# A change to a kernel

A Trainium2 kernel in Tile for eight cores. Each change is traced through the code before it is run; then its result is given, and at the end why.

## The inputs

From the reference program:

~~~python
D_MODEL = 1024
BATCH = 1
SEQ = 512
DEPTH = 1
MIX_WIDTH = D_MODEL
HEAD_DIM = 64
A_WIDTH = D_MODEL // 4
B_WIDTH = D_MODEL // 2
C_WIDTH = D_MODEL // 4
A_HEADS = A_WIDTH // HEAD_DIM
B_HEADS = B_WIDTH // HEAD_DIM
C_GROUPS = C_WIDTH // HEAD_DIM
IN_COLS = 2 * A_WIDTH + 3 * B_WIDTH + 2 * C_WIDTH
CHUNK = 128
MOBA_BLOCK = 256
MOBA_TOPK = 3
Q_BLK = 64
CONV_WIDTH = 31
MEM_LEN = 256
X_HEADS = 4
X_HEAD_DIM = D_MODEL // X_HEADS
D_FF = 4 * D_MODEL
EPS = 1e-6
kernel_name = "hymba_style_gmlp_moba_conformer_hybrid"
_drawn_inputs = setup_float32
def setup_float32(seed: int = 0) -> dict:
    key = jax.random.key(0)
    ks = jax.random.split(key, 24)
    f32 = jnp.float32
    L = DEPTH
    def nrm(k, shape, scale):
        return jax.random.normal(k, shape, f32) * scale
    def gain(k, shape):
        return 1.0 + 0.05 * jax.random.normal(k, shape, f32)
    return {
        "x": nrm(ks[0], (BATCH, SEQ, D_MODEL), 1.0),
        "mem": nrm(ks[1], (BATCH, MEM_LEN, D_MODEL), 1.0),
        "pre_mix_g": gain(ks[2], (L, D_MODEL)),
        "w_in": nrm(ks[3], (L, D_MODEL, IN_COLS), D_MODEL ** -0.5),
        "gate_ln_g": gain(ks[4], (L, A_WIDTH)),
        "gate_ln_b": nrm(ks[5], (L, A_WIDTH), 0.02),
        "w_s": nrm(ks[6], (L, A_HEADS, CHUNK, CHUNK), CHUNK ** -0.5),
        "b_s": nrm(ks[7], (L, A_HEADS, CHUNK), 0.02),
        "w_dw": nrm(ks[8], (L, CONV_WIDTH, C_WIDTH), CONV_WIDTH ** -0.5),
        "b_dw": nrm(ks[9], (L, C_WIDTH), 0.02),
        "conv_gn_g": gain(ks[10], (L, C_WIDTH)),
        "conv_gn_b": nrm(ks[11], (L, C_WIDTH), 0.02),
        "w_out": nrm(ks[12], (L, MIX_WIDTH, D_MODEL), MIX_WIDTH ** -0.5),
        "post_mix_g": gain(ks[13], (L, D_MODEL)),
        "pre_x_g": gain(ks[14], (L, D_MODEL)),
        "mem_g": gain(ks[15], (L, D_MODEL)),
        "w_xq": nrm(ks[16], (L, D_MODEL, D_MODEL), D_MODEL ** -0.5),
        "w_xkv": nrm(ks[17], (L, D_MODEL, 2 * D_MODEL), D_MODEL ** -0.5),
        "w_xo": nrm(ks[18], (L, D_MODEL, D_MODEL), D_MODEL ** -0.5),
        "post_x_g": gain(ks[19], (L, D_MODEL)),
        "pre_ffn_g": gain(ks[20], (L, D_MODEL)),
        "w_ff1": nrm(ks[21], (L, D_MODEL, D_FF), D_MODEL ** -0.5),
        "w_ff2": nrm(ks[22], (L, D_FF, D_MODEL), D_FF ** -0.5),
        "post_ffn_g": gain(ks[23], (L, D_MODEL)),
    }
def setup_float32(seed=0):
    import zlib
    import numpy as np
    out = dict(_drawn_inputs(seed))
    spreads = {}
    factors = {'gate_ln_g': 3.277, 'gate_ln_b': 6.839, 'b_s': 5.301, 'b_dw': 2.715, 'conv_gn_b': 5.599}
    for name, (base, spread) in spreads.items():
        noise = np.random.default_rng([zlib.crc32(name.encode()), seed]).standard_normal(out[name].shape)
        drawn = base * np.exp(spread * noise) if base else spread * noise
        out[name] = __import__('jax').numpy.asarray(drawn.astype(out[name].dtype))
    for name, factor in factors.items():
        out[name] = (out[name] * factor).astype(out[name].dtype)
    return out
def setup_inputs():
    return {k: jnp.asarray(v).astype(jnp.bfloat16) for k, v in setup_float32(0).items()}
~~~

## The kernel

This version passes the check below. Parts that the changes do not touch are left out, as marked.

~~~python
import numpy as np
import ml_dtypes
from concourse import bass, mybir
AXES = ("core_a", "core_b", "hbm")
G8 = [list(range(8))]
NEG = -1.0e30
EPS = 1e-6
def input_shard_spec():
    return {
        "w_ff1": (None, None, AXES),
        "w_ff2": (None, AXES, None),
    }
def _consts():
    bf = ml_dtypes.bfloat16
    i = np.arange(128)
    eye = np.eye(128)
    mask_q = np.where(i[None, :] <= i[:, None], 0.0, NEG)
    mask_k = np.where(i[:, None] <= i[None, :], 0.0, NEG)
    ones = np.ones((128, 128))
    blk64 = (i[:, None] // 64 == i[None, :] // 64) / 64.0
    blk8 = (i[:, None] // 8 == i[None, :] // 8) / 1024.0
    tril = (i[:, None] <= i[None, :]).astype(np.float64)
# ... lines 23 to 28 left out
    for m in range(3):
        sele[32 + m, 16 + m] = 1.0
    cen = np.eye(64) - 1.0 / 64
    ca = np.concatenate([eye, ones], axis=1).astype(bf)
    cb = np.concatenate([mask_q, mask_k, blk64, blk8, tril, sel], axis=1).astype(bf)
    kaug = np.zeros((8, 2, 512))
    perm = np.zeros((8, 128, 128))
    t = np.arange(512)
    for h in range(8):
# ... lines 38 to 41 left out
        for m in range(64):
            src = m if par == 0 else (m + 32) % 64
            perm[h, [src, 64 + src], 64 + m] = 1.0
            perm[h, [src, 64 + src], 0:64] = cen[m]
    return ca, cb, kaug.astype(bf), perm.astype(bf), sele[:, 0:32].astype(bf)
def kernel(tc, ins, outs):
    nc = tc.nc
    bf = mybir.dt.bfloat16
    f32 = mybir.dt.float32
    AL = mybir.AluOpType
    AF = mybir.ActivationFunctionType
    ET = mybir.EngineType
    X = mybir.AxisListType.X
    V, S, T, P, Y = nc.vector, nc.scalar, nc.tensor, nc.gpsimd, nc.sync
    ds = bass.ds
    ca_np, cb_np, kaug_np, perm_np, sele_np = _consts()
    c_ca = nc.inline_tensor(ca_np, name="c_ca")
# ... lines 59 to 64 left out
    def gate(later, earlier):
        tc.add_manual_dep(later.ins, earlier.ins.name,
                          mybir.DependencyInfo(mybir.DependencyClass.Sync, mybir.DependencyReason.DATA), reason="load order")
    with tc.sbuf_pool(name="sb", bufs=1) as sb, tc.sbuf_pool(name="wk", bufs=2) as wk, \
            tc.psum_pool(name="ps", bufs=1) as ps:
        def t(shape, dt, name):
            return sb.tile(shape, dt, name=name)
        def bank(name, shape=None):
            return ps.tile(shape or [128, 512], f32, tag="p", bufs=7, name=name)
        bsa = t([128, 8, 24], f32, "bsa")
        yall = t([128, 8, 64], bf, "yall")
        mT = t([128, 256, 8], bf, "mT")
        kv = t([128, 8, 512], bf, "kv")
# ... lines 78 to 82 left out
        with tc.manual_schedule(engines={ET.PE, ET.Activation, ET.DVE, ET.SP, ET.Pool}), \
                tc.collective(replica_groups=G8, shared_outs=[b[:] for b in landing], sems=len(landing)) as cc:
            def exchange(dst, dst_ap, src_ap, **kw):
                j = next(n for n, b in enumerate(landing) if b is dst)
                inc = cc.remote_dma_broadcast_einops(dst_ap, src_ap, remote_sem=cc.sems[j], **kw)
                cc.wait_inc(cc.sems[j], inc, acquire=[dst[:]])
            ca = t([128, 2, 128], bf, "ca")
            eye, ones = ca[:, 0, :], ca[:, 1, :]
            xt = [t([128, 1024], bf, f"x{i}") for i in range(4)]
            vecs = t([128, 128], bf, "vecs")
            cvec = t([128, 128], bf, "cvec")
# ... lines 94 to 106 left out
            for i in (1, 3):
                S.dma_start(out=xt[i][:], in_=x_d[128 * i:128 * i + 128, :])
            S.preload_act_table_set("natural_log_exp_and_others")
            vec0 = t([8, 128], bf, "vec0")
            Y.dma_start(out=xt[0][:], in_=x_d[0:128, :])
            Y.dma_start(out=vec0[:], in_=ins["pre_mix_g"][0].rearrange("(k p) -> k p", p=128))
            Y.dma_start(out=xt[2][:], in_=x_d[256:384, :])
            pid = nc.sync.partition_id()
            grp = pid // 2
            wva = t([128, 8, 128], bf, "wva")
            Y.dma_start(out=wva[:, :, 0:64], in_=w_in[:, :, ds(pid * 64 + 1536, 64)])
            Y.dma_start(out=wva[:, :, 64:96], in_=w_in[:, :, ds(pid * 32 + 256, 32)])
            Y.dma_start(out=wva[:, :, 96:128], in_=w_in[:, :, ds(pid * 32, 32)])
            wag = t([128, 8, 128], bf, "wag")
            Y.dma_start(out=wag[:, :, 0:64], in_=w_in[:, :, ds(grp * 64 + 2048, 64)])
            Y.dma_start(out=wag[:, :, 64:128], in_=w_in[:, :, ds(grp * 64 + 2304, 64)])
            memo = t([32, 1024], bf, "memo")
            Y.dma_start(out=memo[:], in_=ins["mem"][0][ds(pid * 32, 32), :])
            wqk = t([128, 8, 128], bf, "wqk")
            Y.dma_start(out=wqk[:, :, 0:64], in_=w_in[:, :, ds(pid * 64 + 512, 64)])
            Y.dma_start(out=wqk[:, :, 64:128], in_=w_in[:, :, ds(pid * 64 + 1024, 64)])
            cb = t([128, 6, 128], bf, "cb")
            mask_q, mask_k, blk64, blk8, tril, sel = [cb[:, j, :] for j in range(6)]
            sele = t([128, 32], bf, "sele")
            Y.dma_start(out=cb[:].rearrange("p a b -> p (a b)"), in_=c_cb[:, :])
            qT = t([66, 512], bf, "qT")
            kT = t([66, 512], bf, "kT")
            V.memset(qT[64:66, :], 1.0)
            Y.dma_start(out=kT[64:66, :], in_=c_kaug[ds(pid, 1), :, :].rearrange("a p t -> (a p) t"))
            wkv = t([128, 8, 256], bf, "wkv")
            w_xkv = ins["w_xkv"][0].rearrange("(k p) c -> p k c", p=128)
            Y.dma_start(out=wkv[:, :, 0:128], in_=w_xkv[:, :, ds(pid * 128, 128)])
            Y.dma_start(out=wkv[:, :, 128:256], in_=w_xkv[:, :, ds(pid * 128 + 1024, 128)])
            bs = t([1, 128], bf, "bs")
            Y.dma_start(out=bs[:], in_=ins["b_s"][0][ds(grp, 1), :])
            lng = t([128, 32], bf, "lng")
            lnb = t([128, 32], bf, "lnb")
            Y.dma_start(out=lng[:], in_=ins["gate_ln_g"][0:1, ds(pid * 32, 32)].broadcast_to([128, 32]))
            Y.dma_start(out=lnb[:], in_=ins["gate_ln_b"][0:1, ds(pid * 32, 32)].broadcast_to([128, 32]))
            gmr = t([32, 1024], bf, "gmr")
            Y.dma_start(out=gmr[:], in_=ins["mem_g"][0:1, :].broadcast_to([32, 1024]))
            memg = t([32, 1024], bf, "memg")
            xown = t([64, 1024], bf, "xown")
            Y.dma_start(out=xown[:], in_=x_d[ds(pid * 64, 64), :])
            qid = P.partition_id()
            qgrp = qid // 2
            perm = t([128, 128], bf, "perm")
            P.dma_start(out=cvec[0:31, 0:64], in_=ins["w_dw"][0][:, ds(qgrp * 64, 64)])
            P.dma_start(out=cvec[0:30, 64:128], in_=ins["w_dw"][0][1:31, ds(qgrp * 64, 64)])
            for n, name in enumerate(["b_dw", "conv_gn_g", "conv_gn_b"]):
                P.dma_start(out=cvec[32 + n:33 + n, 0:64], in_=ins[name][0:1, ds(qgrp * 64, 64)])
            P.dma_start(out=perm[:], in_=c_perm[ds(qid, 1), :, :].rearrange("a p t -> (a p) t"))
            P.dma_start(out=sele[:], in_=c_sele[:, :])
            ws = t([128, 128], bf, "ws")
            P.dma_start(out=ws[:], in_=ins["w_s"][0][ds(qgrp, 1), :, :].rearrange("a p t -> (a p) t"))
            wms = [ps.tile([128, 512], f32, tag="w", bufs=1, name="wm")]
            def heat(n):
                for _ in range(n):
                    T.matmul(wms[-1][:], lhsT=warm[:, 0:128], rhs=warm[:], start=True, stop=True)
            heat(8)
            hT = t([128, 8, 512], bf, "hT")
            ss = [t([128, 2], f32, f"ss{i}") for i in range(2)]
            dgr = [t([128, 128], bf, f"dgr{i}") for i in range(4)]
            gmix = t([128, 8], f32, "gmix")
            gp0 = bank("gp0", [128, 8])
            T.matmul(gp0[:], lhsT=vec0[:], rhs=eye[0:8, 0:8], start=True, stop=True)
            heat(3)
            def x_stat(i):
                junk = wk.tile([128, 1024], bf, name="junk")
                acc = ss[i // 2][:, i % 2:i % 2 + 1]
                if i % 2 == 0:
                    V.scalar_tensor_tensor(junk[:], xt[i][:], 2.0 ** -10, xt[i][:], op0=AL.mult, op1=AL.mult, accum_out=acc)
                else:
                    S.activation(junk[:], xt[i][:], AF.Square, scale=1.0 / 32, accum_out=acc)
            def x_rstd(j):
                S.activation(ss[j][:], ss[j][:], AF.Ln, bias=EPS)
                S.activation(ss[j][:], ss[j][:], AF.Exp, scale=-0.5)
                for i in range(2):
                    V.tensor_scalar(dgr[2 * j + i][:], eye, ss[j][:, i:i + 1], None, op0=AL.mult)
            tr = {}
            def x_tr(i):
                pa, pb = bank("tr0"), bank("tr1")
                for k in range(8):
                    T.matmul((pa if k < 4 else pb)[:, 128 * (k % 4):128 * (k % 4) + 128], lhsT=xt[i][:, 128 * k:128 * k + 128],
                             rhs=dgr[i][:], start=(k % 4 == 0), stop=(k % 4 == 3), skip_group_check=True)
                tr[i] = pa, pb
            def x_out(i, h, by, ks=range(4)):
                c = slice(128 * i, 128 * i + 128)
                p = tr[i][h]
                if by is S:
                    for k in ks:
                        S.activation(hT[:, 4 * h + k, c], p[:, 128 * k:128 * k + 128], AF.Copy, scale=gmix[:, 4 * h + k:4 * h + k + 1])
                elif by is P:
                    S.activation(hT[:, 4 * h:4 * h + 4, c], p[:].rearrange("p (k t) -> p k t", k=4), AF.Copy)
# ... lines 201 to 207 left out
            def va_mm(i):
                if not vab:
                    vab.append(bank("va"))
                for k in range(8):
                    T.matmul(vab[0][:, 128 * i:128 * i + 128], lhsT=hT[:, k, 128 * i:128 * i + 128], rhs=wva[:, k, :],
                             start=(i == 0 and k == 0), stop=(i == 3 and k == 7), skip_group_check=True)
            ag = []
            th = t([64, 2, 256], f32, "th")
            def ag_mm(h):
                ag.append(bank("ag", [128, 256]))
                for k in range(8):
                    T.matmul(ag[h][:], lhsT=wag[:, k, :], rhs=hT[:, k, 256 * h:256 * h + 256], start=(k == 0), stop=(k == 7))
            def gated(h):
                c = 256 * h
                V.scalar_tensor_tensor(y2[0:64, 32 + c:288 + c], th[:, h, :], 1.0, ag[h][0:64, :], op0=AL.add, op1=AL.mult)
                V.tensor_copy(y2[64:128, 31 + c:287 + c], y2[0:64, 32 + c:288 + c])
# ... lines 224 to 229 left out
            x_tr(0)
            heat(1)
            x_tr(1)
            x_out(0, 1, P)
            x_out(0, 0, V)
            x_rstd(1)
            x_out(1, 1, P)
            heat(2)
            x_out(1, 0, V)
            x_tr(2)
# ... lines 240 to 265 left out
            mjunk = wk.tile([128, 1024], bf, name="junk")
            S.activation(mjunk[0:32, :], memo[:], AF.Square, scale=1.0 / 32, accum_out=mss[:])
            vu = t([128, 4, 64], bf, "vu")
            S.activation(vu[:], va3[:, :, 64:128], AF.Gelu)
            S.activation(vaug[:, :, 0:64], va3[:, :, 0:64], AF.Copy)
            S.preload_act_table_set("natural_log_exp_and_others")
            bst = t([128, 4, 6], f32, "bst")
            for i in range(4):
                last_bn = V.bn_stats(bst[:, i, :], vu[:, i, 0:32])
            exchange(bsa, bsa[:], bst[:].rearrange("p a b -> p (a b)"), repeat="R p f -> S p R f")
            P.tensor_tensor(memg[:], memo[:], gmr[:], op=AL.mult)
            for n, name in enumerate(["pre_mix_g", "post_mix_g", "pre_x_g", "mem_g", "post_x_g", "pre_ffn_g", "post_ffn_g"]):
                P.dma_start(out=vecs[8 * n:8 * n + 8, :], in_=ins[name][0].rearrange("(k p) -> k p", p=128))
            wo = t([128, 8, 1024], bf, "wo")
            w_out = ins["w_out"][0]
            wob = w_out[256:768, :].rearrange("(r p) c -> p r c", p=64)
            woa = w_out[0:256, :].rearrange("(r p) c -> p r c", p=32)
            woc = w_out[768:1024, :].rearrange("(r p) c -> p r c", p=32)
            def load_wo(h):
                rr = slice(4 * h, 4 * h + 4)
                return [Y.dma_start(out=dst, in_=src)
                        for dst, src in ((wo[0:64, rr], wob[:, rr]), (wo[64:96, rr], woa[:, rr]), (wo[96:128, rr], woc[:, rr]))]
            load_wo(0)
            gate(Y.dma_start(out=wo[0:64, 4:8], in_=wob[:, 4:8]), last_bn)
            wxq = t([128, 8, 1024], bf, "wxq")
            w_xq = ins["w_xq"][0].rearrange("(k p) c -> p k c", p=128)
            qp = []
            def qk_mm(h):
                qp.append([bank("qp", [128, 256]) for j in range(2)])
                for k in range(8):
                    for j in range(2):
                        T.matmul(qp[h][j][64 * j:64 * j + 64, :], lhsT=wqk[:, k, 64 * j:64 * j + 64], rhs=hT[:, k, 256 * h:256 * h + 256],
                                 start=(k == 0), stop=(k == 7), tile_position=(0, 64 * j))
            def qk_out(h):
                c = slice(256 * h, 256 * h + 256)
                V.tensor_copy(kT[0:64, c], qp[h][1][64:128, :])
                if h == 0:
                    V.tensor_copy(qT[0:64, c], qp[h][0][0:64, :])
                else:
                    S.activation(qT[0:64, c], qp[h][0][0:64, :], AF.Copy)
            yT = t([128, 512], bf, "yT")
            att = {}
            def att_s(i):
                c = slice(128 * i, 128 * i + 128)
                n = 128 * (i + 1)
                sp = bank("sp")
                T.matmul(sp[:, 0:n], lhsT=qT[:, c], rhs=kT[:, 0:n], start=True, stop=False, skip_group_check=True)
                T.matmul(sp[:, c], lhsT=eye, rhs=mask_q, start=False, stop=True, skip_group_check=True)
                mx = t([128, 1], f32, f"mx{i}")
                V.reduce_max(mx[:], sp[:, 0:n], axis=X)
                dg = t([128, 128], bf, f"dg{i}")
                V.tensor_scalar(dg[:], eye, mx[:], -1.0, op0=AL.mult, op1=AL.mult)
                att[i] = dg
            def att_t(i):
                c = slice(128 * i, 128 * i + 128)
                n = 128 * (i + 1)
                dg = att[i]
                tp = bank("tp")
                for j in range(i + 1):
                    T.matmul(tp[:, 128 * j:128 * j + 128], lhsT=kT[:, 128 * j:128 * j + 128], rhs=qT[:, c], start=(j == 0), stop=False,
                             skip_group_check=True)
                T.matmul(tp[:, c], lhsT=eye, rhs=mask_k, start=False, stop=False, skip_group_check=True)
                T.matmul(tp[:, 0:n].rearrange("p (j q) -> p j q", q=128), lhsT=ones, rhs=dg[:].unsqueeze(1).broadcast_to([128, i + 1, 128]),
                         start=False, stop=True, skip_group_check=True)
                pT = t([128, 512], bf, f"pT{i}")
                S.activation(pT[:, 0:n], tp[:, 0:n], AF.Exp, scale=0.125)
                att[i] = pT
            def att_v(i, out, first, last):
                pT = att[i]
                for j in range(i + 1):
                    T.matmul(out, lhsT=vaug[:, j, :], rhs=pT[:, 128 * j:128 * j + 128], start=(first and j == 0), stop=(last and j == i),
                             skip_group_check=True)
            cv = ps.tile([128, 256], f32, tag="w", bufs=1, name="cv")
            def conv(lo, hi):
                for m in range(lo, hi):
                    for hf in range(2):
                        T.matmul(cv[64 * hf:64 * hf + 64, :] if m < 16 else cv[64 * hf:64 * hf + 64, :].rearrange("p (a t) -> p a t", a=2),
                                 lhsT=cw[:, m, :], start=(m == 0), stop=(m == 16), tile_position=(0, 64 * hf),
                                 rhs=y2[:, 256 * hf + 2 * m + 2:256 * hf + 2 * m + 258] if m < 16 else
                                 ones.unsqueeze(1).broadcast_to([128, 2, 128]))
            qk_mm(0)
# ... lines 347 to 349 left out
            for hf in range(2):
                T.matmul(small[64 * hf:64 * hf + 64, 0:2], lhsT=perm[:, 64:128], rhs=wcb[:], start=True, stop=True,
                         tile_position=(0, 64 * hf), skip_group_check=True)
            gnc = t([128, 2], f32, "gnc")
            V.tensor_copy(gnc[:], small[:, 0:2])
            qk_out(1)
            conv(0, 6)
            S.activation(mss[:], mss[:], AF.Ln, bias=EPS)
            S.activation(mss[:], mss[:], AF.Exp, scale=-0.5)
            dm = t([32, 32], bf, "dm")
            V.tensor_scalar(dm[:], eye[0:32, 0:32], mss[:], None, op0=AL.mult)
            att_s(0)
            att_s(1)
            conv(6, 10)
            mv = t([128, 4, 2], f32, "mv")
            bsa4 = bsa[:].rearrange("p r (i s) -> p i r s", i=4)
            for n in range(4):
                V.bn_aggr(mv[:, n, :], bsa4[:, n])
            rsa = t([128, 4], f32, "rsa")
            S.activation(rsa[:], mv[:, :, 1], AF.Ln, bias=EPS)
            S.activation(rsa[:], rsa[:], AF.Exp, scale=-0.5)
            utp = bank("utp", [32, 512])
            for i in range(4):
                T.matmul(utp[:, 128 * i:128 * i + 128], lhsT=vu[:, i, 32:64], rhs=eye, start=(i == 0), stop=(i == 3), skip_group_check=True)
            uT = t([32, 512], f32, "uT")
            S.activation(uT[:], utp[:], AF.Copy)
            att_s(2)
            att_s(3)
            conv(10, 17)
            sqc = t([128, 256], bf, "sqc")
            S.activation(sqc[:], cv[:], AF.Square)
            att_t(0)
            mp = bank("mp", [128, 8, 32])
            for k in range(8):
                T.matmul(mp[:, k, :], lhsT=memg[:, 128 * k:128 * k + 128], rhs=dm[:], start=(k == 0), stop=(k == 7), skip_group_check=True)
            mo = t([128, 32, 8], bf, "mo")
            last_m = S.activation(mo[:].rearrange("p t k -> p k t"), mp[:], AF.Copy)
            exchange(mT, mT[:].rearrange("p (r t) k -> p r (t k)", r=8), mo[:].rearrange("p t k -> p (t k)"), repeat="R p f -> S p R f")
            Y.dma_start(out=wo[64:96, 4:8], in_=woa[:, 4:8])
            Y.dma_start(out=wo[96:128, 4:8], in_=woc[:, 4:8])
            gate(Y.dma_start(out=wxq[:, 0:2], in_=w_xq[:, 0:2]), last_m)
            Y.dma_start(out=wxq[:, 2:4], in_=w_xq[:, 2:4])
            att_t(1)
            wps = bank("wps", [128, 128])
            T.matmul(wps[:], lhsT=ws[:], rhs=eye, start=True, stop=True)
            wsT = t([128, 128], bf, "wsT")
            vr = bank("vr", [128, 256])
            T.matmul(vr[:], lhsT=blk64, rhs=sqc[:], start=True, stop=True)
            rsc = t([128, 256], f32, "rsc")
            S.activation(rsc[:], vr[:], AF.Ln, bias=EPS)
            S.activation(rsc[:], rsc[:], AF.Exp, scale=-0.5)
# ... lines 401 to 417 left out
            T.matmul(mxp[:].rearrange("p (i t) -> p i t", i=4), lhsT=ones[0:1, 0:32], rhs=bs[:].unsqueeze(1).broadcast_to([1, 4, 128]),
                     start=True, stop=False, skip_group_check=True)
            for i in range(4):
                T.matmul(mxp[:, 128 * i:128 * i + 128], lhsT=vlb[:, i, :], rhs=wsT[:], start=False, stop=(i == 3), skip_group_check=True)
            att_v(2, op3[0][:, 256:384], False, True)
            op3.append(bank("op", [128, 128]))
# ... lines 424 to 428 left out
            S.activation(lr012[:], op3[0][64:128, :], AF.Ln)
            S.activation(lr012[:], lr012[:], AF.Exp, scale=-1.0)
            lr3 = t([64, 128], f32, "lr3")
            S.activation(lr3[:], op3[1][64:128, :], AF.Ln)
            S.activation(lr3[:], lr3[:], AF.Exp, scale=-1.0)
            V.tensor_tensor(yT[64:96, :], mxp[:], uT[:], op=AL.mult)
            V.scalar_tensor_tensor(yT[96:128, 0:256], xc[0:32, :], gnc[0:32, 1:2], zc[0:32, :], op0=AL.add, op1=AL.mult)
            V.scalar_tensor_tensor(yT[96:128, 256:512], xc[64:96, :], gnc[64:96, 1:2], zc[64:96, :], op0=AL.add, op1=AL.mult)
            kvs = t([128, 512], bf, "kvs")
            kp = bank("kp", [128, 256])
            for k in range(8):
                T.matmul(kp[:], lhsT=wkv[:, k, 0:128], rhs=mT[:, :, k], start=(k == 0), stop=(k == 7))
            vp = bank("vp", [128, 256])
            for j in range(2):
                for k in range(8):
                    T.matmul(vp[:, 128 * j:128 * j + 128], lhsT=mT[:, 128 * j:128 * j + 128, k], rhs=wkv[:, k, 128:256],
                             start=(j == 0 and k == 0), stop=(j == 1 and k == 7), skip_group_check=True)
            late_y = V.tensor_tensor(yT[0:64, 0:384], op3[0][0:64, :], lr012[:], op=AL.mult)
            last_y = V.tensor_tensor(yT[0:64, 384:512], op3[1][0:64, :], lr3[:], op=AL.mult)
            wms.append(ps.tile([128, 512], f32, tag="w", bufs=1, name="wm"))
            exchange(yall, yall[:], yT[:], rearrange="R p (S t) -> S p R t")
            gate(Y.dma_start(out=wxq[:, 4:8], in_=w_xq[:, 4:8]), late_y)
            gps = bank("gps", [128, 64])
            T.matmul(gps[:], lhsT=vecs[:], rhs=eye[:, 0:64], start=True, stop=True)
            gc = t([128, 64], f32, "gc")
            V.tensor_copy(gc[:], gps[:])
            g_pm, g_px, _, g_pox, g_pf = [gc[:, 8 * n:8 * n + 8] for n in range(1, 6)]
            g3p = bank("g3p", [128, 128])
            T.matmul(g3p[:], lhsT=sel, rhs=vecs[:], start=True, stop=True)
            g3 = t([128, 128], f32, "g3")
            V.tensor_copy(g3[:], g3p[:])
# ... lines 460 to 462 left out
            V.tensor_tensor(g2f[:], g_pox, g_pf, op=AL.mult)
            def b8(col, n=64):
                return col.unsqueeze(2).broadcast_to([128, 8, n])
            xop = bank("xop", [128, 8, 64])
            for k in range(8):
                T.matmul(xop[:, k, :], lhsT=xown[:, 128 * k:128 * k + 128], rhs=eye[0:64, 0:64],
                         start=(k == 0), stop=(k == 7), skip_group_check=True)
            xo = t([128, 8, 64], bf, "xo")
            S.activation(xo[:], xop[:], AF.Copy)
            V.tensor_copy(kvs[:, 0:256], kp[:])
            last_kv = S.activation(kvs[:, 256:512], vp[:], AF.Copy)
            exchange(kv, kv[:], kvs[:], repeat="R p f -> S p R f")
            wxo = t([128, 8, 1024], bf, "wxo")
            w_xo = ins["w_xo"][0].rearrange("(k p) c -> p k c", p=128)
            for h in range(2):
                for q in range(2):
                    ch = (slice(None), slice(4 * q, 4 * q + 4), slice(512 * h, 512 * h + 512))
                    gate(Y.dma_start(out=wxo[ch], in_=w_xo[ch]), last_kv)
            wf1 = t([128, 8, 512], bf, "wf1")
            Y.dma_start(out=wf1[:], in_=ins["w_ff1"][0].rearrange("(k p) c -> p k c", p=128))
            wf2 = t([128, 4, 1024], bf, "wf2")
            xg = t([128, 8, 64], bf, "xg")
            V.tensor_tensor(xg[:], xo[:], b8(g_px), op=AL.mult)
            def proj(w, rhs, name, mid=None):
                yps = [bank(name, [128, 4, 64]) for h in range(2)]
                for h in range(2):
                    for r in range(8):
                        for m in range(4):
                            T.matmul(yps[h][:, m, :], lhsT=w[:, r, 512 * h + 128 * m:512 * h + 128 * m + 128], rhs=rhs[r // 4][:, r % 4, :],
                                     start=(r == 0 and m == 0), stop=(r == 7 and m == 3), skip_group_check=True)
                return yps
            def b4(col, h):
                return col[:, 4 * h:4 * h + 4].unsqueeze(2).broadcast_to([128, 4, 64])
            def post_norm(yps, gcomb, xgres, name, done, fill, gpost, cuts):
                sq = wk.tile([128, 8, 64], bf, name="sq")
                t1 = [wk.tile([128, 4, 64], bf, name=f"t1{h}") for h in range(2)]
                t2 = wk.tile([128, 8, 64], bf, name="t2")
                for h in range(2):
                    S.activation(sq[:, 4 * h:4 * h + 4], yps[h][:], AF.Square)
                    V.tensor_tensor(t1[h][:], yps[h][:], b4(gcomb, h), op=AL.mult)
                fill(0)
                V.tensor_tensor(t2[:, 0:4], yps[0][:], b4(gpost, 0), op=AL.mult)
                sp_ = bank("ssp", [128, 64])
                for k in range(8):
                    T.matmul(sp_[:], lhsT=mean_m, rhs=sq[:, k, :], start=(k == 0), stop=(k == 7))
                r = wk.tile([128, 64], f32, name="r")
                S.activation(r[:], sp_[:], AF.Ln, bias=EPS)
                rb = wk.tile([128, 64], bf, name="rb")
                S.activation(rb[:], r[:], AF.Exp, scale=-0.5)
                og = []
                for a, b in cuts:
                    og.append(t([128, b - a, 64], bf, f"{name}{a}"))
                    for h in range(2):
                        lo, hi = max(a, 4 * h), min(b, 4 * h + 4)
                        if lo < hi:
                            tt = t1[h][:, lo - 4 * h:hi - 4 * h]
                            V.tensor_tensor(tt, tt, rb[:].unsqueeze(1).broadcast_to([128, hi - lo, 64]), op=AL.mult)
                            made = V.tensor_tensor(og[-1][:, lo - a:hi - a], tt, xgres[:, lo:hi], op=AL.add)
                    done(og[-1], len(og) - 1, made)
                fill(1)
                for k in range(4, 8):
                    S.activation(t2[:, k, :], yps[1][:, k - 4, :], AF.Copy, scale=gpost[:, k:k + 1])
                return og, rb, t2
            def plain_norm(t2, rb, xres, name):
                oo = t([128, 8, 64], bf, name)
                V.tensor_tensor(t2[:], t2[:], rb[:].unsqueeze(1).broadcast_to([128, 8, 64]), op=AL.mult)
                V.tensor_tensor(oo[:], t2[:], xres, op=AL.add)
                return oo
            yp = proj(wo, (yall[:, 0:4], yall[:, 4:8]), "yp")
            x1g, rb1, t2x = post_norm(yp, g1x[:], xg, "x1g", lambda *_: None, lambda n: heat(2), g_pm, [(0, 4), (4, 8)])
            qp2 = proj(wxq, x1g, "qp2")
            x1 = plain_norm(t2x, rb1, xo[:], "x1")
            sq1 = t([128, 8, 64], bf, "sq1")
            S.activation(sq1[:], x1[:], AF.Square)
            q2 = [t([128, 4, 64], bf, f"q2{h}") for h in range(2)]
            V.tensor_copy(q2[0][:], qp2[0][:])
            V.tensor_copy(q2[1][:], qp2[1][:])
            sc = t([128, 1], f32, "sc")
            def row_scale():
                s1p = bank("s1p", [128, 2])
                for k in range(8):
                    for hp in range(2):
                        T.matmul(s1p[64 * hp:64 * hp + 64, 0:1], lhsT=sq1[:, k, :], rhs=mean_m[:, 0:1], start=(k == 0), stop=(k == 7),
                                 tile_position=(0, 64 * hp), skip_group_check=True)
                S.activation(sc[:], s1p[:, 0:1], AF.Ln, bias=EPS)
                S.activation(sc[:], sc[:], AF.Exp, scale=-0.5, bias=-float(np.log(16.0)))
            p2 = [t([128, 256], bf, f"p2{h}") for h in range(2)]
            mx2 = [t([128, 1], f32, f"mx2{h}") for h in range(2)]
            sm2 = [t([128, 1], f32, f"sm2{h}") for h in range(2)]
            dg2 = [t([128, 128], bf, f"dg2{h}") for h in range(2)]
            pt2 = [t([128, 2, 128], bf, f"pt2{h}") for h in range(2)]
            xs = [bank("xs", [128, 256]) for hh in range(2)]
            for hh in range(2):
                for half in range(2):
                    for hp in range(2):
                        r = 2 * (2 * hh + hp) + half
                        T.matmul(xs[hh][64 * hp:64 * hp + 64, :], lhsT=q2[hh][:, r % 4, :], rhs=kv[:, r, 0:256],
                                 start=(half == 0), stop=(half == 1), tile_position=(0, 64 * hp), skip_group_check=True)
                if hh == 0:
                    row_scale()
                V.reduce_max(mx2[hh][:], xs[hh][:], axis=X)
                V.tensor_scalar(mx2[hh][:], mx2[hh][:], sc[:], -1.0, op0=AL.mult, op1=AL.mult)
                S.activation(p2[hh][:], xs[hh][:], AF.Exp, bias=mx2[hh][:], scale=sc[:], accum_out=sm2[hh][:])
            heat(5)
            for hh in range(2):
                V.reciprocal(sm2[hh][:], sm2[hh][:])
                V.tensor_scalar(dg2[hh][:], eye, sm2[hh][:], None, op0=AL.mult)
            o2 = [t([128, 4, 64], bf, f"o2{h}") for h in range(2)]
            ptp = [bank("ptp", [128, 2, 128]) for hh in range(2)]
            ovp = [bank("ovp", [128, 4, 64]) for hh in range(2)]
            def x_pt(hh):
                for mc in range(2):
                    T.matmul(ptp[hh][:, mc, :], lhsT=p2[hh][:, 128 * mc:128 * mc + 128], rhs=dg2[hh][:],
                             start=(mc == 0), stop=(mc == 1), skip_group_check=True)
            def x_o(hh):
                for hp in range(2):
                    for half in range(2):
                        r = 2 * (2 * hh + hp) + half
                        for mc in range(2):
                            T.matmul(ovp[hh][:, r % 4, :], lhsT=kv[:, r, 256 + 128 * mc:384 + 128 * mc],
                                     rhs=pt2[hh][:, mc, 64 * hp:64 * hp + 64],
                                     start=(hp == 0 and half == 0 and mc == 0), stop=(hp == 1 and half == 1 and mc == 1), skip_group_check=True)
            x_pt(0)
            S.activation(pt2[0][:], ptp[0][:], AF.Copy)
            x_pt(1)
            V.tensor_copy(pt2[1][:], ptp[1][:])
            x_o(0)
            S.activation(o2[0][:], ovp[0][:], AF.Copy)
            x_o(1)
            V.tensor_copy(o2[1][:], ovp[1][:])
            x1f = t([128, 8, 64], bf, "x1f")
            V.tensor_tensor(x1f[:], x1[:], b8(g_pf), op=AL.mult)
            heat(2)
            yp2 = proj(wxo, o2, "yp2")
            last_x2 = []
            def send_x2(og, h, made):
                last_x2.append(made)
                exchange(x2a[h], x2a[h][:].rearrange("p r k t -> p r (k t)"), og[:].rearrange("p k t -> p (k t)"),
                         repeat="R p f -> S p R f")
            x2g, rb2, t2x = post_norm(yp2, g2f[:], x1f, "x2g", send_x2, lambda n: heat(2) if n == 0 else heat(8), g_pox, pieces)
            gate(Y.dma_start(out=wf2[:], in_=ins["w_ff2"][0].rearrange("(k p) c -> p k c", p=128)), last_x2[-1])
            x2 = plain_norm(t2x, rb2, x1[:], "x2")
            x2f = t([128, 4, 128], f32, "x2f")
            ms2b = t([128, 4], bf, "ms2b")
            def own_rows():
                x2t = t([128, 512], bf, "x2t")
                S.activation(x2t[:].rearrange("p (t g) -> p g t", g=8), x2[:], AF.Copy)
                x2p = bank("x2p", [128, 4, 128])
                for c in range(4):
                    T.matmul(x2p[:, c, :], lhsT=x2t[:, 128 * c:128 * c + 128], rhs=eye,
                             start=(c == 0), stop=(c == 3), skip_group_check=True)
                V.tensor_copy(x2f[:], x2p[:])
                ms2 = t([128, 4], f32, "ms2")
                for c in range(4):
                    j2 = wk.tile([128, 128], bf, name="j2")
                    S.activation(j2[:], x2f[:, c, :], AF.Square, accum_out=ms2[:, c:c + 1])
                V.tensor_copy(ms2b[:], ms2[:])
# ... lines 620 to 631 left out
            for m in range(4):
                rl = wk.tile([128, 512], bf, name="rl")
                S.activation(rl[:], fp[m][:], AF.Relu)
                rv = rl[:].rearrange("p (r c t) -> p r c t", r=8, c=4)
                V.tensor_tensor(f1[:, m, :].rearrange("p (c r t) -> p r c t", c=4, r=8), rv, rv, op=AL.mult)
            V.tensor_scalar(e2[:], msp[:], EPS, None, op0=AL.add)
            V.tensor_tensor(e2[:], e2[:], e2[:], op=AL.mult)
            V.tensor_scalar(e2[:], e2[:], EPS, None, op0=AL.mult)
            f2p, fins = {}, {}
            def ff2(c):
                f2p[c] = [bank("f2p") for nh in range(2)]
                for m in range(4):
                    for nh in range(2):
                        T.matmul(f2p[c][nh][:], lhsT=f1[:, m, 128 * c:128 * c + 128], rhs=wf2[:, m, 512 * nh:512 * nh + 512],
                                 start=(m == 0), stop=(m == 3))
            def send_part(c, pc):
                exchange(part[c], part[c][:], pc[:].rearrange("p (g e) -> p g e", g=8), rearrange="R (S t) g e -> S (t g) R e")
            def ff2_out(c):
                pc = wk.tile([128, 1024], bf, name="pc")
                V.tensor_copy(pc[:, 0:512], f2p[c][0][:])
                S.activation(pc[:, 512:1024], f2p[c][1][:], AF.Copy)
                send_part(c, pc)
            def ff2_strip(c, lo, n):
                fb = bank("f2p", [128, n])
                for m in range(4):
                    T.matmul(fb[:], lhsT=f1[:, m, 128 * c:128 * c + 128], rhs=wf2[:, m, lo:lo + n], start=(m == 0), stop=(m == 3))
                return fb
            def fin_sum(c):
# ... lines 660 to 670 left out
                j3 = wk.tile([128, 128], bf, name="j2")
# ... lines 672 to 677 left out
            def fin(c):
# ... lines 679 to 681 left out
                fr = wk.tile([128, 1], f32, name="fr")
                S.activation(fr[:], fm[:, 0:1], AF.Ln, bias=e2[:, c:c + 1])
                S.activation(fr[:], fr[:], AF.Exp, scale=-0.5)
                fo = wk.tile([128, 128], bf, name="fo")
# ... lines 686 to 691 left out
            def store(c):
                o = outs[0][0].rearrange("(r c t) d -> c r t d", r=8, c=4)
                if c < 3:
                    return [Y.dma_start(out=o[c], in_=oa[c][:])]
                return [Y.dma_start(out=o[3, :, 8 * n:8 * n + 8], in_=oa[3 + n][:]) for n in range(2)]
# ... lines 697 to 704 left out
            pc3 = wk.tile([128, 1024], bf, name="pc")
# ... lines 706 to 723 left out
~~~

## The check

Each version is built for the chip and then run in the instruction-level simulator with its race detector on. The run must end, and the outputs must be finite and agree with the reference within bounds. A version can fail by a data race, a semaphore race, a deadlock, NaN or inf, wrong values, a read of memory that it has not written, or a refusal by the build. The simulator fills memory that was never written with NaN and refuses most reads of bytes that still belong to an earlier tile. Tile gives a tile its slot at its first write; tiles of one tag take their slots in the order in which the code first writes them, while other ready work may be reordered; a deadlock over slots is found when the kernel is built.

## Change 1, to the kernel above

~~~diff
--- before.py
+++ after.py
@@ -7,6 +7,7 @@
 EPS = 1e-6
 def input_shard_spec():
     return {
+        "w_xkv": (None, None, AXES),
         "w_ff1": (None, None, AXES),
         "w_ff2": (None, AXES, None),
     }
@@ -134,9 +135,7 @@
             V.memset(qT[64:66, :], 1.0)
             Y.dma_start(out=kT[64:66, :], in_=c_kaug[ds(pid, 1), :, :].rearrange("a p t -> (a p) t"))
             wkv = t([128, 8, 256], bf, "wkv")
-            w_xkv = ins["w_xkv"][0].rearrange("(k p) c -> p k c", p=128)
-            Y.dma_start(out=wkv[:, :, 0:128], in_=w_xkv[:, :, ds(pid * 128, 128)])
-            Y.dma_start(out=wkv[:, :, 128:256], in_=w_xkv[:, :, ds(pid * 128 + 1024, 128)])
+            Y.dma_start(out=wkv[:], in_=ins["w_xkv"][0].rearrange("(k p) c -> p k c", p=128))
             bs = t([1, 128], bf, "bs")
             Y.dma_start(out=bs[:], in_=ins["b_s"][0][ds(grp, 1), :])
             lng = t([128, 32], bf, "lng")
@@ -145,7 +144,6 @@
             Y.dma_start(out=lnb[:], in_=ins["gate_ln_b"][0:1, ds(pid * 32, 32)].broadcast_to([128, 32]))
             gmr = t([32, 1024], bf, "gmr")
             Y.dma_start(out=gmr[:], in_=ins["mem_g"][0:1, :].broadcast_to([32, 1024]))
-            memg = t([32, 1024], bf, "memg")
             xown = t([64, 1024], bf, "xown")
             Y.dma_start(out=xown[:], in_=x_d[ds(pid * 64, 64), :])
             qid = P.partition_id()
@@ -273,7 +271,7 @@
             for i in range(4):
                 last_bn = V.bn_stats(bst[:, i, :], vu[:, i, 0:32])
             exchange(bsa, bsa[:], bst[:].rearrange("p a b -> p (a b)"), repeat="R p f -> S p R f")
-            P.tensor_tensor(memg[:], memo[:], gmr[:], op=AL.mult)
+            P.tensor_tensor(gmr[:], memo[:], gmr[:], op=AL.mult)
             for n, name in enumerate(["pre_mix_g", "post_mix_g", "pre_x_g", "mem_g", "post_x_g", "pre_ffn_g", "post_ffn_g"]):
                 P.dma_start(out=vecs[8 * n:8 * n + 8, :], in_=ins[name][0].rearrange("(k p) -> k p", p=128))
             wo = t([128, 8, 1024], bf, "wo")
@@ -286,9 +284,12 @@
                 return [Y.dma_start(out=dst, in_=src)
                         for dst, src in ((wo[0:64, rr], wob[:, rr]), (wo[64:96, rr], woa[:, rr]), (wo[96:128, rr], woc[:, rr]))]
             load_wo(0)
-            gate(Y.dma_start(out=wo[0:64, 4:8], in_=wob[:, 4:8]), last_bn)
+            Y.dma_start(out=wo[0:64, 4:8], in_=wob[:, 4:8])
+            gate(Y.dma_start(out=wo[64:96, 4:8], in_=woa[:, 4:8]), last_bn)
+            Y.dma_start(out=wo[96:128, 4:8], in_=woc[:, 4:8])
             wxq = t([128, 8, 1024], bf, "wxq")
             w_xq = ins["w_xq"][0].rearrange("(k p) c -> p k c", p=128)
+            Y.dma_start(out=wxq[:, 0:1], in_=w_xq[:, 0:1])
             qp = []
             def qk_mm(h):
                 qp.append([bank("qp", [128, 256]) for j in range(2)])
@@ -360,6 +361,14 @@
             V.tensor_scalar(dm[:], eye[0:32, 0:32], mss[:], None, op0=AL.mult)
             att_s(0)
             att_s(1)
+            mp = bank("mp", [128, 8, 32])
+            for k in range(8):
+                T.matmul(mp[:, k, :], lhsT=gmr[:, 128 * k:128 * k + 128], rhs=dm[:], start=(k == 0), stop=(k == 7), skip_group_check=True)
+            mo = t([128, 32, 8], bf, "mo")
+            last_m = S.activation(mo[:].rearrange("p t k -> p k t"), mp[:], AF.Copy)
+            exchange(mT, mT[:].rearrange("p (r t) k -> p r (t k)", r=8), mo[:].rearrange("p t k -> p (t k)"), repeat="R p f -> S p R f")
+            for a, b in ((1, 3), (3, 5), (5, 6)):
+                gate(Y.dma_start(out=wxq[:, a:b], in_=w_xq[:, a:b]), last_m)
             conv(6, 10)
             mv = t([128, 4, 2], f32, "mv")
             bsa4 = bsa[:].rearrange("p r (i s) -> p i r s", i=4)
@@ -379,16 +388,6 @@
             sqc = t([128, 256], bf, "sqc")
             S.activation(sqc[:], cv[:], AF.Square)
             att_t(0)
-            mp = bank("mp", [128, 8, 32])
-            for k in range(8):
-                T.matmul(mp[:, k, :], lhsT=memg[:, 128 * k:128 * k + 128], rhs=dm[:], start=(k == 0), stop=(k == 7), skip_group_check=True)
-            mo = t([128, 32, 8], bf, "mo")
-            last_m = S.activation(mo[:].rearrange("p t k -> p k t"), mp[:], AF.Copy)
-            exchange(mT, mT[:].rearrange("p (r t) k -> p r (t k)", r=8), mo[:].rearrange("p t k -> p (t k)"), repeat="R p f -> S p R f")
-            Y.dma_start(out=wo[64:96, 4:8], in_=woa[:, 4:8])
-            Y.dma_start(out=wo[96:128, 4:8], in_=woc[:, 4:8])
-            gate(Y.dma_start(out=wxq[:, 0:2], in_=w_xq[:, 0:2]), last_m)
-            Y.dma_start(out=wxq[:, 2:4], in_=w_xq[:, 2:4])
             att_t(1)
             wps = bank("wps", [128, 128])
             T.matmul(wps[:], lhsT=ws[:], rhs=eye, start=True, stop=True)
@@ -435,19 +434,15 @@
             V.scalar_tensor_tensor(yT[96:128, 0:256], xc[0:32, :], gnc[0:32, 1:2], zc[0:32, :], op0=AL.add, op1=AL.mult)
             V.scalar_tensor_tensor(yT[96:128, 256:512], xc[64:96, :], gnc[64:96, 1:2], zc[64:96, :], op0=AL.add, op1=AL.mult)
             kvs = t([128, 512], bf, "kvs")
-            kp = bank("kp", [128, 256])
-            for k in range(8):
-                T.matmul(kp[:], lhsT=wkv[:, k, 0:128], rhs=mT[:, :, k], start=(k == 0), stop=(k == 7))
-            vp = bank("vp", [128, 256])
+            zp = [bank("zp", [128, 256]) for j in range(2)]
             for j in range(2):
                 for k in range(8):
-                    T.matmul(vp[:, 128 * j:128 * j + 128], lhsT=mT[:, 128 * j:128 * j + 128, k], rhs=wkv[:, k, 128:256],
-                             start=(j == 0 and k == 0), stop=(j == 1 and k == 7), skip_group_check=True)
+                    T.matmul(zp[j][:], lhsT=wkv[:, k, 128 * j:128 * j + 128], rhs=mT[:, :, k], start=(k == 0), stop=(k == 7))
             late_y = V.tensor_tensor(yT[0:64, 0:384], op3[0][0:64, :], lr012[:], op=AL.mult)
             last_y = V.tensor_tensor(yT[0:64, 384:512], op3[1][0:64, :], lr3[:], op=AL.mult)
             wms.append(ps.tile([128, 512], f32, tag="w", bufs=1, name="wm"))
             exchange(yall, yall[:], yT[:], rearrange="R p (S t) -> S p R t")
-            gate(Y.dma_start(out=wxq[:, 4:8], in_=w_xq[:, 4:8]), late_y)
+            gate(Y.dma_start(out=wxq[:, 6:8], in_=w_xq[:, 6:8]), late_y)
             gps = bank("gps", [128, 64])
             T.matmul(gps[:], lhsT=vecs[:], rhs=eye[:, 0:64], start=True, stop=True)
             gc = t([128, 64], f32, "gc")
@@ -469,8 +464,8 @@
                          start=(k == 0), stop=(k == 7), skip_group_check=True)
             xo = t([128, 8, 64], bf, "xo")
             S.activation(xo[:], xop[:], AF.Copy)
-            V.tensor_copy(kvs[:, 0:256], kp[:])
-            last_kv = S.activation(kvs[:, 256:512], vp[:], AF.Copy)
+            V.tensor_copy(kvs[:, 0:256], zp[0][:])
+            last_kv = S.activation(kvs[:, 256:512], zp[1][:], AF.Copy)
             exchange(kv, kv[:], kvs[:], repeat="R p f -> S p R f")
             wxo = t([128, 8, 1024], bf, "wxo")
             w_xo = ins["w_xo"][0].rearrange("(k p) c -> p k c", p=128)
@@ -531,13 +526,24 @@
             yp = proj(wo, (yall[:, 0:4], yall[:, 4:8]), "yp")
             x1g, rb1, t2x = post_norm(yp, g1x[:], xg, "x1g", lambda *_: None, lambda n: heat(2), g_pm, [(0, 4), (4, 8)])
             qp2 = proj(wxq, x1g, "qp2")
-            x1 = plain_norm(t2x, rb1, xo[:], "x1")
+            x1 = plain_norm(t2x, rb1, xo[:], "x1r")
             sq1 = t([128, 8, 64], bf, "sq1")
             S.activation(sq1[:], x1[:], AF.Square)
             q2 = [t([128, 4, 64], bf, f"q2{h}") for h in range(2)]
             V.tensor_copy(q2[0][:], qp2[0][:])
             V.tensor_copy(q2[1][:], qp2[1][:])
             sc = t([128, 1], f32, "sc")
+            def v_tr(h, by):
+                vtp = bank("vtp")
+                for mc in range(2):
+                    for half in range(2):
+                        c = 256 * mc + 128 * half
+                        T.matmul(vtp[:, c:c + 128], lhsT=kv[:, 4 + h, 256 * half + 128 * mc:256 * half + 128 * mc + 128], rhs=eye,
+                                 start=(c == 0), stop=(c == 384), skip_group_check=True)
+                if by is S:
+                    S.activation(xt[h][:, 0:512], vtp[:], AF.Copy)
+                else:
+                    V.tensor_copy(xt[h][:, 0:512], vtp[:])
             def row_scale():
                 s1p = bank("s1p", [128, 2])
                 for k in range(8):
@@ -556,14 +562,15 @@
                 for half in range(2):
                     for hp in range(2):
                         r = 2 * (2 * hh + hp) + half
-                        T.matmul(xs[hh][64 * hp:64 * hp + 64, :], lhsT=q2[hh][:, r % 4, :], rhs=kv[:, r, 0:256],
+                        T.matmul(xs[hh][64 * hp:64 * hp + 64, :], lhsT=q2[hh][:, r % 4, :], rhs=kv[:, r // 2, 256 * half:256 * half + 256],
                                  start=(half == 0), stop=(half == 1), tile_position=(0, 64 * hp), skip_group_check=True)
                 if hh == 0:
                     row_scale()
                 V.reduce_max(mx2[hh][:], xs[hh][:], axis=X)
                 V.tensor_scalar(mx2[hh][:], mx2[hh][:], sc[:], -1.0, op0=AL.mult, op1=AL.mult)
                 S.activation(p2[hh][:], xs[hh][:], AF.Exp, bias=mx2[hh][:], scale=sc[:], accum_out=sm2[hh][:])
-            heat(5)
+            v_tr(0, S)
+            v_tr(1, V)
             for hh in range(2):
                 V.reciprocal(sm2[hh][:], sm2[hh][:])
                 V.tensor_scalar(dg2[hh][:], eye, sm2[hh][:], None, op0=AL.mult)
@@ -579,12 +586,14 @@
                     for half in range(2):
                         r = 2 * (2 * hh + hp) + half
                         for mc in range(2):
-                            T.matmul(ovp[hh][:, r % 4, :], lhsT=kv[:, r, 256 + 128 * mc:384 + 128 * mc],
+                            T.matmul(ovp[hh][:, r % 4, :], lhsT=xt[r // 2][:, 256 * mc + 128 * half:256 * mc + 128 * half + 128],
                                      rhs=pt2[hh][:, mc, 64 * hp:64 * hp + 64],
                                      start=(hp == 0 and half == 0 and mc == 0), stop=(hp == 1 and half == 1 and mc == 1), skip_group_check=True)
+            v_tr(2, S)
             x_pt(0)
             S.activation(pt2[0][:], ptp[0][:], AF.Copy)
             x_pt(1)
+            v_tr(3, V)
             V.tensor_copy(pt2[1][:], ptp[1][:])
             x_o(0)
             S.activation(o2[0][:], ovp[0][:], AF.Copy)
@@ -601,7 +610,7 @@
                          repeat="R p f -> S p R f")
             x2g, rb2, t2x = post_norm(yp2, g2f[:], x1f, "x2g", send_x2, lambda n: heat(2) if n == 0 else heat(8), g_pox, pieces)
             gate(Y.dma_start(out=wf2[:], in_=ins["w_ff2"][0].rearrange("(k p) c -> p k c", p=128)), last_x2[-1])
-            x2 = plain_norm(t2x, rb2, x1[:], "x2")
+            x2 = plain_norm(t2x, rb2, x1[:], "x2r")
             x2f = t([128, 4, 128], f32, "x2f")
             ms2b = t([128, 4], bf, "ms2b")
             def own_rows():
~~~

### Trace

1. Hunks in order.
 - `input_shard_spec`: `w_xkv` is split over columns, so a core's slice is [1024, 256].
 - `wkv` is filled by one DMA on `Y`.
 - `memg` is gone; `gmr` is multiplied in place on Pool.
 - `wo[64:96, 4:8]` and `wo[96:128, 4:8]` load earlier; `wxq[:, 0:1]` is new there.
 - `mp`, `mo` and the `mT` exchange move from after `att_t(0)` to after `att_s(1)`; `wxq` chunks 1:3, 3:5, 5:6 are gated on `last_m`.
 - `kp`, `vp` become `zp[0]`, `zp[1]`, tag "p"; the last `wxq` chunk is 6:8.
 - `x1`, `x2` tiles are named "x1r", "x2r".
 - `v_tr` uses tag "p" and writes `xt[h][:, 0:512]`; `heat(5)` goes.
 - `xs` and `x_o` index `kv` and `xt` anew.

2. Shard and load. 2048 columns over 8 cores give 256 each. `ins["w_xkv"][0].rearrange("(k p) c -> p k c", p=128)` is [128, 8, 256], the shape of `wkv`. Shard n holds columns 256n to 256n+255. With `X_HEAD_DIM` 256, shards 0..3 are K heads 0..3 and shards 4..7 are V heads 0..3. This needs shard number to equal exchange rank. `w_ff1` and `w_ff2` would tolerate any common order, since the partial sums are added, so they do not prove it. The axis tuple listed major to minor, with `grp = pid // 2` pairing neighbours, fits the natural numbering; the printed lines do not settle it further. This stays a small residual risk.

3. `zp`. `zp[j]` is `wkv[:, k, 128j:128j+128]` transposed times `mT[:, :, k]`, summed over k = 0..7: [128 features of half j, 256 tokens]. Each is 1 KiB of f32 in its own bank, with start at k=0 and stop at k=7. The copies put half 0 in `kvs[:, 0:256]` and half 1 in `kvs[:, 256:512]`, filling the tile. After the exchange, `kv[:, R, 256*half + token]` is feature half of head R (K), or of head R-4 (V).

4. Scores. First trip hh=0, half=0, hp=0: r=0, `q2[0][:, 0]` against `kv[:, 0, 0:256]`. Middle, hh=0, half=1, hp=1: r=3, `q2[0][:, 3]` (features 384..511) against `kv[:, 1, 256:512]`, head 1 half 1. Last: r=7, `q2[1][:, 3]` against `kv[:, 3, 256:512]`. Head = r // 2 throughout, and the values match the earlier K slices.

5. Values. `v_tr(h)` takes `kv[:, 4 + h, 256*half + 128*mc : +128]`, features by tokens, times `eye`, giving tokens by features at c = 256*mc + 128*half. The order of c is 0, 128, 256, 384, so start falls on the first matmul and stop on the last. The Trainium skill's PSUM page says a start clears only written-bits over the bank, and later matmuls overwrite where the bit is clear. All four column blocks are disjoint and start comes only once, so no partial sum is lost. 512 f32 fill exactly one bank. `x_o` reads `xt[r // 2][:, 256*mc + 128*half : +128]`: for r=5, mc=1 this is `xt[2][:, 384:512]`, written by `v_tr(2, S)` from mc=1, half=1. It contracts tokens with `pt2[hh][:, mc, ...]`, as before.

6. Is every `xt[h]` written before `x_o`? `v_tr(0, S)` and `v_tr(1, V)` precede the normalisation; `v_tr(2, S)` precedes `x_pt(0)`; `v_tr(3, V)` follows `x_pt(1)`, before `x_o(0)`. `x_o(0)` has r 0..3, hence `xt[0]` and `xt[1]`; `x_o(1)` has `xt[2]` and `xt[3]`. All four are ready in program order, and Tile adds the cross-engine waits.

7. Does a later tile already own the slot of `xt[1]`? The inputs are named `f"x{i}"`, so "x1" and "x2" were shared by the later residual tiles in the `bufs=1` pool. Had those names stayed, `v_tr(1, V)` would write into bytes that `x1` had taken. `plain_norm(t2x, rb1, xo[:], "x1r")` and `"x2r"` remove that clash. No printed tile is called "x0" or "x3"; "x1f", "x2f", "x1g0" differ. The old readers of `xt`, `x_stat` and `x_tr`, are far earlier.

8. Space. `memg` frees 1024*2 = 2048 bytes per partition; "x1r" and "x2r" take 8*64*2 = 1024 each. The net is 0, so nothing new is demanded.

9. In-place `gmr`. `P.tensor_tensor(gmr[:], memo[:], gmr[:], op=AL.mult)` has identical input and output patterns, in SBUF only, which is legal for Pool. The write is element over element on each core's own partitions. `gmr` comes from a `Y` DMA, and `mp` reads it on PE; both are tracked dependencies. `memg` has no printed reader left.

10. Moved `mp`. `dm` is made just before `att_s(0)` from `mss`, whose Ln and Exp are above it. `mo` and `last_m` are defined before their gates. Can `mp` starve for a bank? Both `qp` pairs are drained by `qk_out`, and `sp` 0 and 1 by `reduce_max`, all earlier in program order; `mp` itself is read at once. The allocation of `small` is left out, but its printed read is also earlier. At most a few of 7 slots stay open, so no reader lies behind the waiting matmul.

11. Late banks. At `zp`, `op3[0]` and `op3[1]` are still open, plus two `zp`: the same count as `kp` and `vp`, followed by `gps`, `g3p` and `xop`. At `v_tr(0)` both `xs` tiles and `s1p` have had their readers issued. First writes then run vtp, vtp, vtp, ptp0, ptp1, vtp, ovp0, ovp1; open tiles never approach 7, because slots come at first write and not at the `bank("ovp", ...)` call.

12. Load gates. `wo` columns 4:8 have all three row ranges. `wxq` covers 0:1, 1:3, 3:5, 5:6, 6:8, that is 8 without a gap. Could `Y` hang at `last_m`? That needs `memo`, `gmr`, `mss` and `eye`; the `Y` loads among them are queued earlier. `last_bn` likewise depends only on earlier loads. `late_y` needs `ws`, `bs` and `wkv`, all issued before its gate.

13. Exchange order. Sends are now bsa, mT, then the read of `bsa`, on separate `cc.sems[j]`. Each core sends `mT` without needing another core's `mT`, so no cross-core cycle forms. `mT` and `kv` are landed once each, and `wait_inc(..., acquire=[dst[:]])` still covers the reads by `zp`, `xs` and `v_tr`.

14. Weighing. No certain fault appears. The riskiest new access is the late write of `xt[1]` and `xt[2]`, which the "x1r" and "x2r" names close. What remains is the correspondence of shard number and rank, which would show as wrong values. The forecast is a pass.

Verdict before the run: it passes the check (chance of passing: 88 in 100).

### Result

The version passed the check.

## Why change 1 passed

A near version deadlocked:

~~~text
concourse.bass_interp.DeadlockException: Deadlock detected!
Tile x1_844 (needed by I-846, InstTensorTensor from kernel.py::525) is waiting for a slot of tag 'x1' (without tag= or offset=, a tile's tag is its name) of pool 'sb' (bufs=1); all of that tag's slots are held by x1_126.
If the tiles on a line above must be live at the same time, raise bufs= for their tag or give some of them another tag.
Core 0, ins I-848, InstActivation from kernel.py::532 deadlocked waiting for instruction I-846, InstTensorTensor from kernel.py::525 to complete in instruction I-848
[cut]
~~~

From that version to this one:

~~~diff
--- before.py
+++ after.py
@@ -145,5 +145,4 @@
             gmr = t([32, 1024], bf, "gmr")
             Y.dma_start(out=gmr[:], in_=ins["mem_g"][0:1, :].broadcast_to([32, 1024]))
-            memg = t([32, 1024], bf, "memg")
             xown = t([64, 1024], bf, "xown")
             Y.dma_start(out=xown[:], in_=x_d[ds(pid * 64, 64), :])
@@ -273,5 +272,5 @@
                 last_bn = V.bn_stats(bst[:, i, :], vu[:, i, 0:32])
             exchange(bsa, bsa[:], bst[:].rearrange("p a b -> p (a b)"), repeat="R p f -> S p R f")
-            P.tensor_tensor(memg[:], memo[:], gmr[:], op=AL.mult)
+            P.tensor_tensor(gmr[:], memo[:], gmr[:], op=AL.mult)
             for n, name in enumerate(["pre_mix_g", "post_mix_g", "pre_x_g", "mem_g", "post_x_g", "pre_ffn_g", "post_ffn_g"]):
                 P.dma_start(out=vecs[8 * n:8 * n + 8, :], in_=ins[name][0].rearrange("(k p) -> k p", p=128))
@@ -365,5 +364,5 @@
             mp = bank("mp", [128, 8, 32])
             for k in range(8):
-                T.matmul(mp[:, k, :], lhsT=memg[:, 128 * k:128 * k + 128], rhs=dm[:], start=(k == 0), stop=(k == 7), skip_group_check=True)
+                T.matmul(mp[:, k, :], lhsT=gmr[:, 128 * k:128 * k + 128], rhs=dm[:], start=(k == 0), stop=(k == 7), skip_group_check=True)
             mo = t([128, 32, 8], bf, "mo")
             last_m = S.activation(mo[:].rearrange("p t k -> p k t"), mp[:], AF.Copy)
@@ -528,5 +527,5 @@
             x1g, rb1, t2x = post_norm(yp, g1x[:], xg, "x1g", lambda *_: None, lambda n: heat(2), g_pm, [(0, 4), (4, 8)])
             qp2 = proj(wxq, x1g, "qp2")
-            x1 = plain_norm(t2x, rb1, xo[:], "x1")
+            x1 = plain_norm(t2x, rb1, xo[:], "x1r")
             sq1 = t([128, 8, 64], bf, "sq1")
             S.activation(sq1[:], x1[:], AF.Square)
@@ -612,5 +611,5 @@
             x2g, rb2, t2x = post_norm(yp2, g2f[:], x1f, "x2g", send_x2, lambda n: heat(2) if n == 0 else heat(8), g_pox, pieces)
             gate(Y.dma_start(out=wf2[:], in_=ins["w_ff2"][0].rearrange("(k p) c -> p k c", p=128)), last_x2[-1])
-            x2 = plain_norm(t2x, rb2, x1[:], "x2")
+            x2 = plain_norm(t2x, rb2, x1[:], "x2r")
             x2f = t([128, 4, 128], f32, "x2f")
             ms2b = t([128, 4], bf, "ms2b")
~~~

The likeliest place to break is the second use of `xt[1]`. The inputs are named `f"x{i}"`, so `xt[1]` is the tile "x1" of pool 'sb' with `bufs=1`. `v_tr(1, V)` writes it and `x_o(0)` reads it, both after `x1 = plain_norm(t2x, rb1, xo[:], "x1r")`.

The message states the rule: without tag= or offset=, a tile's tag is its name, and a tile waits until that tag has a free slot. With "x1" kept, `x1_844` needed the only slot, still held by `x1_126`, which is `xt[1]`. That slot could be freed only after the later `v_tr(1, V)` and `x_o(0)`. `x_o(0)` reads `pt2[0]`, which comes through `p2[0]`, `sc` and `sq1` from `x1` itself, so it cannot run before the blocked `InstTensorTensor` I-846. `sq1`'s activation, likely I-848, waits for I-846. In the code, the `V` copy in `v_tr(1, V)` also comes after I-846. The build therefore stopped, and no program existed.

The name "x1r" gives the residual its own slot and breaks the cycle. In the kernel before the change, "x1" was shared safely because the last printed readers of `xt[1]`, `x_stat` and `x_tr`, come long before `plain_norm`.

"x2r" is less decisive: `x2` is first written after `x_o(1)`, the last user of `xt[2]`. Keeping "x2" would likely build (not run).

On a chip. No chip run of this version is shown, and a pass in the simulator leaves that open.

The trace in hindsight. The forecast was right. Step 7 decided it by finding the shared names, but its mechanism is false: "`v_tr(1, V)` would write into bytes that `x1` had taken". `x1` never gets the slot, because `x1_126` holds it until its last use, so the build deadlocks. Steps 7 and 14 also credit "x2r" with closing a clash, yet in printed order `x2` is first written after `x_o(1)`.

Step 12's "`late_y` needs `ws`, `bs` and `wkv`" is false for `wkv`: `late_y` reads `op3[0]` and `lr012`, and `ws` and `bs` matter only through work placed earlier in the code, such as the `mxp` matmuls on PE, which come before `att_v(2, op3[0][:, 256:384], False, True)`, and the `V` read of `mxp`.

Step 2 guessed that shard number equals exchange rank; the pass settles that in the simulator. Steps 10 and 12 touch left-out lines.

To carry over. When a change reuses an old tile later and its tag has only one slot (as in a `bufs=1` pool, for tiles without tag=, offset= or a bufs= of their own), check whether another tile of the same tag is first written before that new last use; if the old tile's remaining work depends on that write or must queue behind it, the build deadlocks.
